# A change to a kernel

A Trainium2 kernel in raw Bass. Each change is traced through the code before it is run; then its result is given, and at the end why.

## The inputs

From the reference program:

~~~python
D_MODEL = 1024
BATCH = 1
SEQ = 512
DEPTH = 2
N_MIXERS = 2
ROPE_THETA = 500000.0
RMS_EPS = 1e-6
Q_BLOCK = 128
MLA_HEADS = 16
MLA_NOPE = 128
MLA_ROPE = 64
MLA_V = 128
MLA_QK = MLA_NOPE + MLA_ROPE
MLA_Q_LORA = 384
MLA_KV_LORA = 256
MLA_IN = MLA_Q_LORA + MLA_KV_LORA + MLA_ROPE + MLA_HEADS * MLA_V
NSA_HEADS = 16
NSA_GROUPS = 4
NSA_HPG = NSA_HEADS // NSA_GROUPS
NSA_DK = 96
NSA_DV = 64
NSA_ROT = NSA_DK // 4
CMP_LEN = 32
CMP_STRIDE = 16
SEL_LEN = 64
N_SELECT = 16
WINDOW = 512
NSA_Q_BLOCK = 64
SEL_FORCE = 1e4
NSA_SIZES = (NSA_HEADS * NSA_DK,
             NSA_GROUPS * NSA_DK, NSA_GROUPS * NSA_DV,
             NSA_GROUPS * NSA_DK, NSA_GROUPS * NSA_DV,
             NSA_GROUPS * NSA_DK, NSA_GROUPS * NSA_DV,
             3 * NSA_HEADS, NSA_HEADS * NSA_DV)
NSA_IN = sum(NSA_SIZES)
kernel_name = "hybrid_mla_nsa_gated_trunk"
_drawn_inputs = setup_inputs
def setup_inputs(seed: int = 0) -> dict:
    key = jax.random.key(seed)
    k = jax.random.split(key, 24)
    n_mla = (DEPTH + N_MIXERS - 1) // N_MIXERS
    n_nsa = (DEPTH + N_MIXERS - 2) // N_MIXERS
    def dense(kk, shape):
        return jax.random.normal(kk, shape, jnp.float32) * shape[-2] ** -0.5
    def gain(kk, shape):
        return 1.0 + 0.05 * jax.random.normal(kk, shape, jnp.float32)
    x = jax.random.normal(k[0], (BATCH, SEQ, D_MODEL), jnp.float32)
    offsets = jax.random.randint(k[1], (BATCH, 1), 0, 1024, dtype=jnp.int32)
    positions = offsets + jnp.arange(SEQ, dtype=jnp.int32)[None, :]
    return {
        "x": x,
        "positions": positions,
        "norm_g": gain(k[2], (DEPTH, D_MODEL)),
        "mla_w_in": dense(k[3], (n_mla, D_MODEL, MLA_IN)),
        "mla_g_cq": gain(k[4], (n_mla, MLA_Q_LORA)),
        "mla_w_uq": dense(k[5], (n_mla, MLA_Q_LORA, MLA_HEADS * MLA_QK)),
        "mla_g_ckv": gain(k[6], (n_mla, MLA_KV_LORA)),
        "mla_w_ukv": dense(k[7], (n_mla, MLA_KV_LORA, MLA_HEADS * (MLA_NOPE + MLA_V))),
        "mla_g_q": gain(k[8], (n_mla, MLA_QK)),
        "mla_g_k": gain(k[9], (n_mla, MLA_QK)),
        "mla_w_out": dense(k[10], (n_mla, MLA_HEADS * MLA_V, D_MODEL)),
        "nsa_w_in": dense(k[11], (n_nsa, D_MODEL, NSA_IN)),
        "nsa_g_q": gain(k[12], (n_nsa, NSA_DK)),
        "nsa_g_k": gain(k[13], (n_nsa, 3, NSA_DK)),
        "nsa_pe_k": 0.02 * jax.random.normal(k[14], (n_nsa, CMP_LEN, NSA_DK), jnp.float32),
        "nsa_w1_k": dense(k[15], (n_nsa, CMP_LEN * NSA_DK, NSA_DK)),
        "nsa_w2_k": dense(k[16], (n_nsa, NSA_DK, NSA_DK)),
        "nsa_pe_v": 0.02 * jax.random.normal(k[17], (n_nsa, CMP_LEN, NSA_DV), jnp.float32),
        "nsa_w1_v": dense(k[18], (n_nsa, CMP_LEN * NSA_DV, NSA_DV)),
        "nsa_w2_v": dense(k[19], (n_nsa, NSA_DV, NSA_DV)),
        "nsa_w_out": dense(k[20], (n_nsa, NSA_HEADS * NSA_DV, D_MODEL)),
    }
def setup_inputs(seed=0):
    import zlib
    import numpy as np
    out = dict(_drawn_inputs(seed))
    spreads = {}
    factors = {'norm_g': 3.798,
     'mla_g_cq': 8.0,
     'mla_g_ckv': 7.961,
     'mla_g_q': 8.0,
     'mla_g_k': 8.0,
     'nsa_g_q': 8.0,
     'nsa_g_k': 8.0,
     'nsa_pe_k': 8.0,
     'nsa_pe_v': 64.0}
    for name, (base, spread) in spreads.items():
        noise = np.random.default_rng([zlib.crc32(name.encode()), seed]).standard_normal(out[name].shape)
        drawn = base * np.exp(spread * noise) if base else spread * noise
        out[name] = __import__('jax').numpy.asarray(drawn.astype(out[name].dtype))
    for name, factor in factors.items():
        out[name] = (out[name] * factor).astype(out[name].dtype)
    return out
~~~

## The kernel

This version passes the check below. Parts that the changes do not touch are left out, as marked.

~~~python
from contextlib import ExitStack
import numpy as np
import concourse.bass as bass
from concourse import mybir
F32 = mybir.dt.float32
F32R = mybir.dt.float32r
BF16 = mybir.dt.bfloat16
I32 = mybir.dt.int32
ACT = mybir.ActivationFunctionType
ALU = mybir.AluOpType
AX = mybir.AxisListType
P = 128
SEQ, DM = 512, 1024
NT = SEQ // P
# ... lines 15 to 19 left out
H = 16
# ... lines 21 to 25 left out
ZZ = H * DV0
# ... lines 27 to 36 left out
QW = H * DK
# ... lines 38 to 43 left out
GW = 3 * H
Z1 = H * DV
# ... lines 46 to 70 left out
def trunk(nc, x, positions, inv_freq, norm_g, mla_w_in, mla_g_cq, mla_w_uq, mla_g_ckv, mla_w_ukv,
          mla_g_q, mla_g_k, mla_w_out, nsa_w_in, nsa_g_q, nsa_g_k, nsa_pe_k, nsa_w1_k, nsa_w2_k,
          nsa_pe_v, nsa_w1_v, nsa_w2_v, nsa_w_out, out):
    with ExitStack() as whole:
# ... lines 75 to 117 left out
        kT_lo = at_slab("kT_lo", 120, [DK, 2, G, SEQ], F32R)
        v_diag = at_slab("v_diag", 53, [P, G, NT, DV])
        kcT = at_slab("kcT", 57, [DK, 2, G, NC], F32R)
        with ExitStack() as layer:
            z_sb = at_slab("z_sb", 0, [P, NT, ZZ])
            with ExitStack() as ctx:
                place = lambda name, off, shape, dt=F32: nc.alloc_sbuf_tensor_at(name, shape, dt, offset=slab_at + 32 * KB + off)
                c_hi = place("c_hi", 0, [P, KQ + KKV, SEQ], F32R)
                c_lo = place("c_lo", 10 * KB, [P, KQ + KKV, SEQ], F32R)
                kpe_sb = place("kpe_sb", 20 * KB, [P, NT, ROPE])
                kpe_ms = place("kpe_ms", 21 * KB, [P, NT, 2])
                ms_x = place("ms_x", 21 * KB + 32, [P, NT])
                ms_c = place("ms_c", 21 * KB + 64, [P, NT, 2])
                negmax = place("negmax", 21 * KB + 128, [P, 2, NT])
                rowsum = place("rowsum", 21 * KB + 160, [P, 2, NT])
                rinv = place("rinv", 21 * KB + 192, [P, NT])
                ms_q = place("ms_q", 21 * KB + 224, [P, NT, 2])
                ms_k = place("ms_k", 21 * KB + 256, [P, NT])
                h_hi = place("h_hi", 22 * KB, [P, DM // P, SEQ], F32R)
                h_lo = place("h_lo", 38 * KB, [P, DM // P, SEQ], F32R)
                qn = place("qn", 22 * KB, [P, QRING, 2, WIDE])
                kv_sb = place("kv_sb", 38 * KB, [P, 4 * NT, WKV])
                c_sb = place("c_sb", 54 * KB, [P, NT, CC])
                junk_x = place("junk_x", 65 * KB, [P, DM])
                junk_c = place("junk_c", 69 * KB, [P, CQ])
                rot_pe = place("rot_pe", 71 * KB, [P, 4, NT, HALF0])
                pos_i = place("pos_i", 75 * KB, [P, NT + 1], I32)
                pos_f = place("pos_f", 75 * KB + 32, [P, NT + 1])
                freq = place("freq", 75 * KB + 64, [P, FREQS])
                ang = place("ang", 76 * KB, [P, (NT + 1) * FREQS])
                turns = place("turns", 77 * KB, [P, (NT + 1) * FREQS])
                red = place("red", 78 * KB, [P, (NT + 1) * FREQS])
                quarter = place("quarter", 79 * KB, [P, (NT + 1) * FREQS])
                g_rows = place("g_rows", 80 * KB, [32, P])
                warm = place("warm", 81 * KB, [P, P])
                zeros = place("zeros", 82 * KB, [P, NT * NC])
                HALF, NZ = CW // 2, ZZ // CW
                h_sum = [(place(f"h_sum_hi{n}", (80 + 8 * n) * KB, [P, KP, HALF], F32R),
                          place(f"h_sum_lo{n}", (84 + 8 * n) * KB, [P, KP, HALF], F32R)) for n in range(3)]
                h_part = [place(f"h_part{n}", (84 + 8 * n) * KB, [P, KP, HALF]) for n in range(3)]
                h_sum4 = place("h_sum4", 65 * KB, [P, KP, HALF])
                w_diff = place("w_diff", 76 * KB, [P, KP, HALF])
                wh_first = place("wh_first", 54 * KB, [P, KQ * WQ + KKV * WKV])
                qkT_hi = [place(f"qkT_hi{a}", (54 + 8 * a) * KB, [P, 4, SEQ], F32R) for a in range(2)]
                qkT_lo = [place(f"qkT_lo{a}", (70 + 8 * a) * KB, [P, 3, SEQ], F32R) for a in range(2)]
                kn = place("kn", 86 * KB, [P, QRING, WIDE])
                rot = place("rotq", 92 * KB, [P, 4, 2, HALF0])
                sq_junk = place("sq_junk", 93 * KB, [P, 2 * QK + NOPE])
                below = [place(f"below{a}", (76 + 8 * a) * KB, [P, SEQ]) for a in range(2)]
                prob = place("prob", 95 * KB, [P, 2, SEQ])
                probT = place("probT", 99 * KB, [P, 2, SEQ])
                pos_loaded, gains_loaded, rows_loaded, clear = (sem(n) for n in (
                    "pos_loaded", "gains_loaded", "rows_loaded", "clear"))
                x_in = [sem(f"x_in{t}") for t in range(NT)]
                made, g_turned, g_copied, x_turned, h_hi_made, h_lo_made = (sem(n) for n in (
                    "made", "g_turned", "g_copied", "x_turned", "h_hi_made", "h_lo_made"))
                table_ready, angle_step, x_squared, r_made = (sem(n) for n in (
                    "table_ready", "angle_step", "x_squared", "r_made"))
                a_landed = [sem(f"a_landed{s}") for s in range(2)]
                a_hi, a_lo, a_lo0, a_used, a_done, c_left = (sem(n) for n in (
                    "a_hi", "a_lo", "a_lo0", "a_used", "a_done", "cx_left"))
                c_squared, c_factor, c_turned, c_hi_made, c_lo_made = (sem(n) for n in (
                    "c_squared", "c_factor", "c_turned", "c_hi_made", "c_lo_made"))
                s_made, s_hi, s_lo = sem("s_made"), sem("s_hi"), sem("s_lo")
                t_made, z_hi, z_lo, z_used, z_copied, z_sum, dve_z = (sem(n) for n in (
                    "t_made", "z_hi", "z_lo", "z_used", "z_copied", "z_sum", "dve_z"))
                kpe_step, pool_a, tables_done = sem("kpe_step"), sem("pool_a"), sem("tables_done")
                head_w = lambda b: b[:, :, :].rearrange("p k c -> p (k c)")[:, 0:KQ * WQ + KKV * WKV]
                wh_hi, wh_lo = [head_w(b) for b in w_hi], [head_w(b) for b in w_lo]
                wh_raw = lambda p: (wh_first, head_w(w_raw[0]), head_w(w_raw[1]))[min(p, 2)]
                score_bank, pt_bank, o_bank = [bank[0], bank[1]], bank[2], bank[3]
                x_bank = [bank[6], bank[7]]
                wq_landed, wq_hi_made, wq_ready = sem("wq_landed"), sem("wq_hi_made"), sem("wq_ready")
                wk_landed, wk_hi_made, wk_ready = sem("wk_landed"), sem("wk_hi_made"), sem("wk_ready")
                q_done, q_squares, q_factors, q_scaled, q_rotated = (sem(n) for n in (
                    "q_done", "q_squares", "q_factors", "q_scaled", "q_rotated"))
                kv_done, k_squares, kv_out, k_factors, k_scaled, k_rotated = (sem(n) for n in (
                    "kv_done", "k_squares", "kv_out", "k_factors", "k_scaled", "k_rotated"))
                x_free = sem("x_free")
                x_done, x_hi = sem("x_done"), sem("x_hi")
# ... lines 198 to 204 stand in the diff
                kv_of = lambda m: bank[1] if m < 2 * NT and m % 2 else bank[5]
                k_tile = lambda s: s - KV0 if 0 <= s - KV0 < SLOTS0 else None
                x_tile = lambda s: s - T0 if 0 <= s - T0 < SLOTS0 else None
                q_weights = lambda s: (s + 12) // 8 if (s + 12) % 8 == 0 and (s + 12) // 8 < H // 2 else None
                k_weights = lambda s: (s + 10) // 4 if (s + 10) % 4 == 0 and (s + 10) // 4 < H else None
                wq_of = lambda w, k: w[:, k * WQ:(k + 1) * WQ]
                wkv_of = lambda w, k: w[:, KQ * WQ + k * WKV:KQ * WQ + (k + 1) * WKV]
                chunks = [(0, CC // 2), (CC // 2, CC // 2)] + [(CC + c * CW, CW) for c in range(ZZ // CW)]
                NCC = 2
                NB = 7 * NZ
                LATENT_AT = (8, 11, 13, 15, 17)
                at_raw = lambda r, c: w_raw[r][:, :, c * HALF:(c + 1) * HALF]
                in_ring = lambda ring, i: ring[i % 4 // 2][:, :, i % 2 * HALF:(i % 2 + 1) * HALF]
                w_block = [at_raw(0, 0), at_raw(0, 0), w_diff[:, :, :], at_raw(0, 1), at_raw(1, 0), at_raw(1, 1),
                           w_diff[:, :, :]]
                is_diff = lambda b: b in (1, 2, 3, 6)
                diffs = lambda i: 4 * (i // 7) + (0, 1, 2, 3, 3, 3, 4)[i % 7]
                h_half = lambda k, t: (h_hi[:, k * KP:(k + 1) * KP, t * HALF:(t + 1) * HALF],
                                       h_lo[:, k * KP:(k + 1) * KP, t * HALF:(t + 1) * HALF])
                h_block = [h_half(0, 0), h_sum[0], h_sum[1], h_sum[2], h_half(1, 0), h_half(0, 1), h_half(1, 1)]
                z_bank = lambda i: bank[i % 4 if i < NB - 2 else (3, 2)[i - NB + 2]]
                bank_user = lambda i: i - 4 if i < NB - 2 else i - (3, 5)[i - NB + 2]
                Z_STEPS = 7
                two = lambda b: b[:, :].rearrange("p (t c) -> p t c", t=2)
                def z_at(q, t, c):
                    return z_sb[:, 2 * t:2 * t + 2, q * CW + c * HALF:q * CW + (c + 1) * HALF]
                w_rows = mla_w_in[0].rearrange("(k p) c -> p k c", p=P)
                row = lambda ap: ap.rearrange("(a d) -> a d", a=1)
                o_hi = at_slab("o_hi", 86, [P, ZZ // P, SEQ], F32R)
                o_lo = at_slab("o_lo", 54, [P, ZZ // P, SEQ], F32R)
                h1_hi = at_slab("h1_hi", 0, [P, DM // P, SEQ], F32R)
                h1_lo = at_slab("h1_lo", 16, [P, DM // P, SEQ], F32R)
                sq = [at_slab(f"sq1_{b}", 58 + 1.5 * b, [P, G * DK]) for b in range(3)]
                rot1 = [at_slab(f"rot1_{b}", 62.5 + 0.75 * b, [P, 4, G, HALF1]) for b in range(2)]
                kcvc = at_slab("kcvc", 88, [P, NT, CVW])
                SLOTS = (G * SEQ + LCMP) // STRIDE
                ctv = at_slab("ctv", 64, [DV, STRIDE, SLOTS])
                PER = SEQ // STRIDE
                by_phase = lambda rows: rows.rearrange("d (m s) -> d s m", s=STRIDE)
                w1k = at_slab("w1k", 104, [DK, LCMP, DK])
                w1v = at_slab("w1v", 116, [DV, LCMP, DV])
                ctk = at_slab("ctk", 124, [DK, STRIDE, SLOTS])
                w2k, w2v = at_slab("w2k", 98.25, [DK, DK]), at_slab("w2v", 98.75, [DV, DV])
                pek, pev = at_slab("pek", 99, [LCMP, DK]), at_slab("pev", 99.5, [LCMP, DV])
                biask, biasv = at_slab("biask", 99.875, [DK, 1]), at_slab("biasv", 99.9375, [DV, 1])
                hidk, hidv = at_slab("hidk", 100, [DK, G, NC]), at_slab("hidv", 100.5, [DV, G, NC])
                vcmp, kcmp = at_slab("vcmp", 101, [NC, G, DV]), at_slab("kcmp", 102, [P, DK])
                mean = at_slab("mean1", 136, [P, 3 * NT * 2 + 1, G])
                ms_r = at_slab("ms_r", 136.5, [P, NT])
                junk_x1 = at_slab("junk_x1", 130, [P, DM])
                item, KCMP = [], 8
                for b, c0 in ((1, KS), (2, KW)):
                    for t in range(NT):
                        item.append((kvr[:, t, c0:c0 + G * DK], gk1[:, b, :], t, G))
                item.append((kcmp[:, :], gk1[:, 0, :], NT, 1))
                for g in range(G):
                    for t in range(NT):
                        item.append((qs[:, t, g * G * DK:(g + 1) * G * DK], gq1[:, :], t, G))
                m_landed = [sem(f"m_landed{b}") for b in range(2)]
                m_hi, m_lo, m_done, x1_left, n_left = (sem(n) for n in ("m_hi", "m_lo", "m_done", "x1_left", "n_left"))
                o_turned, o_hi_made, o_lo_made = sem("o_turned"), sem("o_hi_made"), sem("o_lo_made")
                x1_turned, h1_hi_made, h1_lo_made, x1_squared, r1_made = (sem(n) for n in (
                    "x1_turned", "h1_hi_made", "h1_lo_made", "x1_squared", "r1_made"))
                small_in, w1k_in, w1v_in, spread = sem("small_in"), sem("w1k_in"), sem("w1v_in"), sem("spread")
                pe_turned, pe_copied, kc_turned, kc_copied, vc_turned, vc_copied = (sem(n) for n in (
                    "pe_turned", "pe_copied", "kc_turned", "kc_copied", "vc_turned", "vc_copied"))
                hidk_done, hidv_done, bias_copied, hidden, cmp_done, cmp_out, cleared = (sem(n) for n in (
                    "hidk_done", "hidv_done", "bias_copied", "hidden", "cmp_done", "cmp_out", "cleared"))
                squared1, averaged1, factor1, scaled1, multiplied1, normed1 = (sem(n) for n in (
                    "squared1", "averaged1", "factor1", "scaled1", "multiplied1", "normed1"))
                kt_turned, kt_hi, kt_lo, gate_act, pool_m = (sem(n) for n in (
                    "kt_turned", "kt_hi", "kt_lo", "gate_act", "pool_m"))
                OUT_PIECES, OUT_J = 8, 4
                KV_CHUNKS, KV_W = 4, (2 * CVW + CVW + GW) // 4
                mid = [(mla_w_out[0], j * KP, c * CW, CW) for c in range(2) for j in range(OUT_J)]
                in_cols = ([(QW + c * KV_W, KV_W) for c in range(KV_CHUNKS)] + [(c * CW, CW) for c in range(QW // CW)]
                           + [(QW + KV_CHUNKS * KV_W + c * CW, CW) for c in range(Z1 // CW)])
                mid += [(nsa_w_in[0], j * KP, c0, width) for c0, width in in_cols for j in range(2)]
                NM, NIN = len(mid), len(in_cols)
                def sparse_attention():
# ... lines 285 to 339 left out
                    def tensor(pe):
# ... lines 341 to 416 left out
                        def compressed_scores(n):
                            a = n % 2
                            pe.wait_ge(q_lo, min(n + 2, H))
# ... lines 420 to 464 left out
                        def out_products():
                            for c in range(OC):
                                for j in range(2):
                                    pe.wait_ge(w_lo_made, 2 * c + j + 1)
                                    for t in range(NT):
                                        if c == 0 and j == 0 and t == NT - 1:
                                            pe.wait_ge(o_left, 2 * H - 1)
                                        if c == 1 and j == 0 and t == 0:
                                            pe.wait_ge(o_left, 2 * H)
                                            pe.wait_ge(cv_left, H)
# ... lines 475 to 484 left out
                        def attend():
                            turn_max(0)
                            for n in range(H):
                                more = n + 1 < H
# ... lines 489 to 529 left out
                    def scalar(act):
# ... lines 531 to 553 left out
                        def attend():
                            max_row(0)
                            for n in range(H):
                                exponential(n, 0)
                                exponential(n, 1)
                                if n + 1 < H:
                                    high(n + 1)
                                for u in range(2, U):
                                    if n + 1 == H and u == U - 1:
# ... lines 563 to 567 left out
                                if n + 1 < H:
# ... lines 569 to 576 left out
                    def gpsimd(pool):
# ... lines 578 to 583 left out
                        for n in range(H):
# ... lines 585 to 594 left out
                    def vector(dve):
# ... lines 596 to 662 left out
                        for n in range(H):
                            more = n + 1 < H
# ... lines 665 to 700 left out
                def _(sp):
# ... lines 702 to 762 left out
                    def mid_piece(g):
# ... lines 764 to 767 left out
                        if g == 1:
                            sp.wait_ge(wq_ready, H // 2)
                            sp.wait_ge(wk_ready, H)
# ... lines 771 to 776 left out
                    for s in range(KV0, SLOTS0):
# ... lines 778 to 800 left out
                def slots(step, first=KV0):
                    for s in range(first, SLOTS0 + 2):
                        step(s)
                @block.tensor
                def _(pe):
# ... lines 806 to 917 left out
                    def turn(m):
# ... lines 919 to 921 left out
                        pe.wait_ge(k_rotated, m + 1)
# ... lines 923 to 966 left out
                    def step(s):
                        if 0 <= s < SLOTS0:
# ... lines 969 to 973 left out
                        if s >= SLOTS0 - 2:
                            turn_o(s - SLOTS0 + 2)
                        if 2 <= s:
                            values(s - 2)
                        if 1 <= s <= SLOTS0:
# ... lines 979 to 981 left out
                    def turn_o(k):
                        if k == 0:
                            pe.wait_ge(q_scaled, H // 2 * NT)
                            pe.wait_ge(kv_out, SLOTS0)
# ... lines 986 to 1007 left out
                    def out_products():
                        for g in range(OUT_J):
                            pe.wait_ge(m_lo, g + 1)
                            for k in range(KP):
                                kt = g * KP + k
                                pe.wait_ge(o_lo_made, kt + 1)
                                for t in range(NT):
                                    if kt == 0 and t == NT - 1:
                                        pe.wait_ge(o_free, 4 * H + 1)
# ... lines 1017 to 1133 left out
                    slots(step, KV0 + 1)
# ... lines 1135 to 1138 left out
                def _(act):
# ... lines 1140 to 1175 left out
                        elif b == 0:
                            act.wait_ge(a_landed[0], 16 * (NCC + q + 1))
                        else:
                            act.wait_ge(a_landed[1], 16 * (NCC + q + 1))
                        nc.scalar.activation(in_ring(w_hi, i), w_block[b], ACT.Copy).then_inc(z_hi, 1)
                    def z_copy(q):
                        act.wait_ge(z_used, 7 * q + 1)
                        nc.scalar.activation(z_at(q, 0, 0), two(z_bank(7 * q)), ACT.Copy).then_inc(z_copied, 1)
                    def silu_z(q, t, c, step):
                        act.wait_ge(z_sum, Z_STEPS * q + step)
                        for u in range(2):
                            at = z_at(q, t, c)[:, u, :]
                            nc.scalar.activation(at, at, ACT.Silu, scale=ms_x[:, 2 * t + u:2 * t + u + 1])
                    def z_leave(p):
                        q, b = p // 7, p % 7
                        if b == 3:
                            silu_z(q, 1, 1, 3)
                        if b == 4:
                            silu_z(q, 0, 0, 5)
                        if b == 5:
                            silu_z(q, 0, 1, 6)
                        if b == 6:
                            silu_z(q, 1, 0, 7)
                    def c_square(j):
                        t, s = j // 3, j % 3
                        act.wait_ge(c_left, NT + t + 1)
                        if j:
                            act.wait_ge(c_squared, j)
                        c0, width, over, total = ((0, CQ, CQ, ms_c[:, t, 0:1]), (CQ, CKV, CKV, ms_c[:, t, 1:2]),
                                                  (CQ + CKV, ROPE, QK, kpe_ms[:, t, 1:2]))[s]
                        nc.scalar.activation(junk_c[:, 0:width], c_sb[:, t, c0:c0 + width], ACT.Square,
                                             scale=float(over) ** -0.5, accum_out=total).then_inc(c_squared, 1)
                    hi(0)
                    act.wait_ge(g_copied, 1)
                    for k in range(DM // P):
                        act.wait_ge(x_turned, k + 1)
                        nc.scalar.activation(h_hi[:, k, :], bank[k][:, :], ACT.Copy, scale=g_x[0][:, k:k + 1]
                                             ).then_inc(h_hi_made, 1)
                    hi(1)
                    for t in range(NT):
                        nc.scalar.activation(junk_x[:, :], x_sb[:, t, :], ACT.Square, scale=float(DM) ** -0.5,
                                             accum_out=ms_x[:, t:t + 1]).then_inc(x_squared, 1)
                        act.wait_ge(x_squared, t + 1)
                    act.wait_ge(table_ready, 1)
                    nc.scalar.activation(tsin[:, :, :].rearrange("p t f -> p (t f)"), red[:, :], ACT.Sin)
                    nc.scalar.activation(tcos[:, :, :].rearrange("p t f -> p (t f)"), quarter[:, :],
                                         ACT.Sin).then_inc(tables_done, 1)
                    hi(2)
                    hi(3)
                    sum_hi(0)
                    sum_hi(1)
                    block_hi(0)
                    sum_hi(2)
                    block_hi(1)
                    act.wait_ge(r_made, 1)
                    def split_q(p):
                        act.wait_ge(wq_landed, 16 * p + 16)
                        if p < 2:
                            act.wait_ge(z_used, NB - 2 + 2 * p)
                        if p > 1:
                            act.wait_ge(q_done, NT * (p - 1))
                        nc.scalar.activation(wh_hi[p % 2][:, 0:KQ * WQ], wh_raw(p)[:, 0:KQ * WQ], ACT.Copy).then_inc(wq_hi_made, 1)
                    def split_kv(n):
                        act.wait_ge(wk_landed, 16 * n + 16)
                        if n < 2:
                            act.wait_ge(z_used, NB - 2 + 2 * n)
                        if n > 1:
                            act.wait_ge(kv_done, NT * (n - 1))
                        nc.scalar.activation(wh_hi[n % 2][:, KQ * WQ:], wh_raw(n)[:, KQ * WQ:], ACT.Copy).then_inc(wk_hi_made, 1)
                    def q_stats(m):
                        act.wait_ge(q_done, m + 1)
                        if m:
                            act.wait_ge(q_squares, m)
                        for c in range(2):
                            last = nc.scalar.activation(sq_junk[:, c * QK:(c + 1) * QK], q_of(m)[:, c * QK:(c + 1) * QK], ACT.Square,
                                                        scale=float(QK) ** -0.5, accum_out=ms_q[:, m % NT, c:c + 1])
                        last.then_inc(q_squares, 1)
                    def kv_stats(m):
                        act.wait_ge(kv_done, m + 1)
                        if m:
# ... lines 1256 to 1261 stand in the diff
                            act.wait_ge(c_factor, 1)
                        nc.scalar.activation(kv_sb[:, m % (4 * NT), :], kv_of(m)[:, 0:WKV], ACT.Copy,
                                             scale=ms_c[:, m % NT, 1:2]).then_inc(kv_out, 1)
                    def high(m):
                        act.wait_ge(x_done, m + 1)
                        t = m % NT
                        nc.scalar.activation(qkT_hi[m // NT % 2][:, :, t * P:(t + 1) * P],
                                             x_bank[m % 2][:, :].rearrange("p (a t) -> p a t", a=4),
                                             ACT.Copy).then_inc(x_hi, 1)
                    def exponential(s):
                        act.wait_ge(max_done, s + 1)
                        a, i = s // NT % 2, s % NT
                        keys = (i + 1) * P
                        nc.scalar.activation(prob[:, i % 2, 0:keys], below[i % 2][:, 0:keys], ACT.Exp, scale=-1.0,
                                             bias=negmax[:, a, i:i + 1], accum_out=rowsum[:, a, i:i + 1]
                                             ).then_inc(exp_done, 1)
                    def probs_out(s):
                        act.wait_ge(t_done, s + 1)
                        i = s % NT
                        nc.scalar.activation(probT[:, i % 2, 0:(i + 1) * P], pt_bank[:, 0:(i + 1) * P],
                                             ACT.Copy).then_inc(pt_ready, 1)
                    def step(s):
                        if q_tile(s - 1):
                            q_stats(q_tile(s - 1))
                        if x_tile(s) is not None:
                            high(x_tile(s))
                        if k_tile(s):
                            kv_stats(k_tile(s))
                        if (q_weights(s) or 0) > 1:
                            split_q(q_weights(s))
                        if (k_weights(s) or 0) > 1:
                            split_kv(k_weights(s))
                        if 1 <= s <= SLOTS0 and s % NT != 3:
                            probs_out(s - 1)
                        if 0 <= s < SLOTS0:
                            exponential(s)
                        if s == 0:
                            z_leave(NB - 1)
                        if s == SLOTS0 - 7:
                            mid_high(0)
                        if s == SLOTS0 - 3:
                            mid_high(1)
                        if s >= SLOTS0 - 1:
                            o_high(s - SLOTS0 + 1)
                    def mid_high(g):
                        act.wait_ge(m_landed[g % 2], 16 * (g // 2 + 1))
                        if g < 2:
                            act.wait_ge(kv_done, NT * (H - 1 + g))
                            act.wait_ge(q_done, NT * (H // 2 - 1 + g))
                        else:
                            act.wait_ge(m_done, NT * (g - 1))
                        width = mid[g][3]
                        nc.scalar.activation(w_hi[g % 2][:, :, 0:width], w_raw[g % 2][:, :, 0:width],
                                             ACT.Copy).then_inc(m_hi, 1)
                    def o_high(k):
                        act.wait_ge(o_turned, k + 1)
                        nc.scalar.activation(o_hi[:, k, :], bank[4 + k % 4][:, :], ACT.Copy).then_inc(o_hi_made, 1)
                    def x1_high(k):
                        act.wait_ge(x1_turned, k + 1)
                        nc.scalar.activation(h1_hi[:, k, :], bank[4 + k % 4][:, :], ACT.Copy,
                                             scale=g_x[1][:, k:k + 1]).then_inc(h1_hi_made, 1)
                    def x1_square(t):
                        act.wait_ge(x1_left, NT + t + 1)
                        nc.scalar.activation(junk_x1[:, :], x_sb[:, t, :], ACT.Square, scale=float(DM) ** -0.5,
                                             accum_out=ms_r[:, t:t + 1]).then_inc(x1_squared, 1)
                        act.wait_ge(x1_squared, t + 1)
                    def leave(c, t):
                        act.wait_ge(m_done, NT * (OUT_PIECES + 2 * c + 1) + t + 1)
                        width, r = in_cols[c][1], ms_r[:, t:t + 1]
                        flat = lambda dst, d0, s0, s1: (dst[:, t, d0:d0 + s1 - s0], bank[t][:, s0:s1])
                        def spaced(d0, s0):
                            return (kvr[:, t, d0:d0 + G * DV1].rearrange("p (g d) -> p g d", g=G)[:, :, 0:DV],
                                    bank[t][:, s0:s0 + G * DV].rearrange("p (g d) -> p g d", g=G))
                        k0, k1 = 2 * KV_W - CVW, 3 * KV_W - CVW
                        s_end, w_start = G * DK - k0, G * (DK + DV) - k0
                        w_end = G * (2 * DK + DV) - k1
                        parts = {0: [flat(kcvc, 0, 0, KV_W)],
                                 1: [flat(kcvc, KV_W, 0, CVW - KV_W), flat(kvr, 0, CVW - KV_W, KV_W)],
                                 2: [flat(kvr, k0, 0, s_end), spaced(VS, s_end), flat(kvr, KW, w_start, KV_W)],
                                 3: [flat(kvr, KW + KV_W - w_start, 0, w_end), spaced(VW, w_end),
# ... lines 1342 to 1452 left out
                def _(pool):
# ... lines 1454 to 1496 left out
                    def k_factor(m):
# ... lines 1498 to 1503 left out
                        nc.gpsimd.tensor_tensor(kn[:, m % QRING, 0:2 * ROPE].rearrange("p (c d) -> p c d", c=2),
                                                kpe_sb[:, t:t + 1, :].to_broadcast([P, 2, ROPE]),
                                                at.unsqueeze(1).to_broadcast([P, 2, ROPE]), ALU.mult).then_inc(k_rotated, 1)
# ... lines 1507 to 1568 left out
                def _(dve):
# ... lines 1570 to 1795 left out
                    def step(s):
                        if 0 <= s < SLOTS0:
# ... lines 1798 to 1802 left out
                        if 1 <= s <= SLOTS0 and s % NT == 3:
                            probs_out(s - 1)
                        if s == T0:
# ... lines 1806 to 1816 left out
                        if s >= SLOTS0 - 1:
                            o_low(s - SLOTS0 + 1)
# ... lines 1819 to 1953 left out
~~~

## The check

Each version is built for the chip and then run in the instruction-level simulator with its race detector on. The run must end, and the outputs must be finite and agree with the reference within bounds. A version can fail by a data race, a semaphore race, a deadlock, NaN or inf, wrong values, a read of memory that it has not written, or a refusal by the build. The simulator fills memory that was never written with NaN and refuses most reads of bytes that still belong to an earlier tile.

## Change 1, to the kernel above

~~~diff
--- before.py
+++ after.py
@@ -198,7 +198,7 @@
                 s_done, max_done, exp_done = sem("s_done"), sem("max_done"), sem("exp_done")
                 t_done, pt_ready, pv_done, o_free = sem("t_done"), sem("pt_ready"), sem("pv_done"), sem("o_free")
                 dve_sem, pool_sem = sem("dve_o_mla"), sem("pool_o_mla")
-                SLOTS0, KV0, T0 = H * NT, -8, -4
+                SLOTS0, KV0, T0 = H * NT, -8, -3
                 q_at = {KV0 + m if m < NT else 2 * m - 10: m for m in range(H // 2 * NT)}
                 q_tile = q_at.get
                 q_of = lambda m: bank[(4, 0, 3, 2)[m]] if m < NT else bank[4]
@@ -1256,6 +1256,7 @@
                             act.wait_ge(k_squares, m)
                         if m >= NT:
                             act.wait_ge(k_scaled, m - NT + 1)
+                            act.wait_ge(k_rotated, m - NT + 1)
                         nc.scalar.activation(sq_junk[:, 2 * QK:], kv_of(m)[:, 0:NOPE], ACT.Square,
                                              scale=float(QK) ** -0.5, accum_out=ms_k[:, m % NT:m % NT + 1]).then_inc(k_squares, 1)
                         if m == 0:
~~~

### Trace

1. Hunk 1 alters `T0` from -4 to -3 in `SLOTS0, KV0, T0 = H * NT, -8, -3`. It moves `x_tile = lambda s: s - T0 if 0 <= s - T0 < SLOTS0 else None`, and every use of `T0`, such as the vector step's `if s == T0:`. It touches `x_bank` (banks 6 and 7), `qkT_hi`, `qkT_lo` and the semaphores `x_done`, `x_hi`, `x_free`.
Hunk 2 adds `act.wait_ge(k_rotated, m - NT + 1)` to `kv_stats` on the scalar engine, under `if m >= NT`. It touches no buffer itself; the neighbouring writes go to `sq_junk`, `ms_k` and `kv_sb`.

2. Slot arithmetic: SLOTS0 = 16*4 = 64. Tile m is now transposed at s = m-3, so tile 0 at -3, tile 3 at 0, tile 63 at 60. Before, tile 3 was at -1 and tile 63 at 59. Score slot s = 0 (head 0, row block i = 0) uses keys `(i + 1) * P` = 128, so causally slot i needs only key tiles 0..i of its head. Slot s therefore needs tile s, which is made at slot s-3. For head n, slot 4n+i needs tile 4n+i. The data exist three slots ahead of use.

3. Does any engine wait for a tile that comes later in its own queue? Scalar `step(s)` does `high(x_tile(s))`, which is tile s+3, before `exponential(s)`. `exponential(0)` waits `max_done >= 1`, needing scores 0 from tiles 0 only, or tiles 0..3 if a whole-head wait is used; `high(3)` at s = 0 precedes it in queue order. On the tensor queue the order inside `step` is not printed between `if 0 <= s < SLOTS0:` and the turn, nor is the score wait. A score wait for slot s+1 would still find tile s+1 made earlier.

4. Does the later turn overwrite live `qkT_hi`? `qkT_hi[m // NT % 2]` alternates by head. Tile 8 (head 2, buffer 0) comes at s = 5, while head 0 scores end at slot 3. Before it came at s = 4. Moving later relaxes this reuse.

5. `turn(m)` waits `k_rotated, m + 1`. Tile m of keys is produced at `k_tile` slot m-8: stats for m at s = m-8, transposition at s = m-3. The distance grows from 4 to 5. How deep are the rings between? `qn` and `kn` are `[P, QRING, ...]`; `QRING`'s value is left out. `kn` spans 86 KB to 92 KB, where `rot` begins; `WIDE` columns of 4 bytes, 2 * ROPE + NOPE = 256 elements = 1024 bytes, gives QRING at most 6. So `kn[:, m % QRING]` for tile m+QRING reuses the slot of tile m.

6. Can the ring reuse then close a cycle? k_scaled/k_rotated for tile m+QRING must come after tile m has been turned. Take scalar at slot s: `high(s + 3)` first, then `kv_stats(s + 8)`. Its old wait is `k_scaled >= s + 5`, that is tile s+4 scaled. The new wait is `k_rotated >= s + 5`, that is tile s+4 rotated. Tile s+4 reuses the slot of tile s-2 under a six-deep ring; tile s-2 was turned at slot s-5. That turn is behind, so no cycle comes from here.

7. Who makes `k_rotated` for tile s+4? `k_factor(m)` on Pool ends with `.then_inc(k_rotated, 1)`, reading `kpe_sb` and a factor `at` derived from tile m's statistics. Tile s+4's `kv_stats` ran at scalar slot s-4, so its inputs exist. First trip: m = 4 at s = -4 waits `k_rotated >= 1`, tile 0, whose stats precede at s = -8 or the prologue. Last trip: m = 63 at s = 55 waits 60 of 64. Reachable.

8. Why the new wait? `ms_k[:, m % NT]` is rewritten by tile m+4; Pool's rotated read of a factor may use it. The added wait orders Pool's read of tile m before that write, so it only adds an order. `k_rotated` is incremented by Pool in tile order; a threshold m-3 names one producer.

9. End of the loop: x tile 63 is now at s = 60 rather than 59. Banks 6 and 7 are also used by `turn_o`: `o_high(k)` reads `bank[4 + k % 4]`. `turn_o(0)` runs at s = 62, `turn_o(1)` at 63. k = 2 at 64 uses bank 6, k = 3 at 65 bank 7. Tile 63 uses `x_bank[1]` = bank 7 at slot 60; scalar `high(63)` at s = 60 and the low read come before later outputs. Scalar `probs_out(s - 1)` and `exponential` thereafter follow in queue, and scores 63 need tile 63's split, so tensor cannot reach values(62) at 64 without it.

10. Other overlays: `o_lo` at slab 54 KB covers 54+32 KB = up to 86, and `qkT_hi` buffers sit at slab 32+54 = 86 KB and 94, under `o_hi` at 86. `o_high(0)` at s = 63 writes slab 86 to 88, inside `qkT_hi0`, which held head 14; its last scores are slot 59. `mid_high(0)` at s = 57 waits `kv_done >= 60`, `q_done >= 28`, untouched. `turn_o(0)` waits `q_scaled` and `kv_out >= 64`, also untouched.

11. Start: banks 6, 7 and `below` share regions with z work; a later first turn relaxes that. `x_tile(-4)` no longer exists; `slots(step, KV0 + 1)` still reaches s = -3. `if s == T0:` in Vector now runs at -3, with its body left out, so its relation to the first low part moves together with it.

12. The riskiest point is the tensor ordering of turns against ring reuse in the hidden lines. With Q tiles, `q_at` gives q tile m at 2m-10, each covering two heads; q tile 4 (heads 2,3) at s = -2 reuses `qn` ring slot 0 if QRING is 4. Its previous occupant, q tile 0, serves k tiles 0 and 4 (heads 0 and 1, block 0). Tile 4 is turned at s = 1, formerly 0. Scalar `q_stats(4)` at s = -1 waits only for `q_done`. Does anything then wait for q tile 4 scaled before slot 1?

13. `qn`, `[P, QRING, 2, WIDE]`, has room from 22 KB to 38 KB: 16 KB over 2*1024 = 2048 bytes gives QRING up to 8, though `kn` limits it to 6. The Vector scaling at its slot would wait for turn 4; if queued before `max` work of slots feeding turn 4, a cycle would arise. Its slot is unprinted, so the Trainium skill and the printed lines settle nothing there.

14. Forecast: no printed line yields a fault. The riskiest new access is the later turn of tile 4 against `qn` reuse; the printed chain of waits, `x_done` and `k_rotated`, only gains slack elsewhere. A hang through the ring is the leading alternative; a pass is more probable.

Verdict before the run: it passes the check (chance of passing: 62 in 100).

### Result

The version passed the check. It also gave the right result on a Trainium2 chip.

## Why change 1 passed

A near version failed with a data race:

~~~text
RaceCondition: Single-core race (core 0)
WRITE(ms_k_67) without proper synchronization with prior op READ(ms_k_67) which is Pool instruction #26, but this WRITE is only synchronized with Pool instructions through #25.
Prior Instruction I-9005 :  PL TensorTensor wait:S[k_factors]>=1 out=[dt.float32@kn_102_set:[[1536, 128], [1, 128]]] in=[dt.float32@kpe_sb_59_set:[[256, 128], [0, 2], [1, 64]], dt.float32@ms_k_67_set:[[4, 128], [0, 2], [0, 64]]] op=AluOpType.mult  update:S[k_rotated]++1
[cut]
~~~

From that version to this one:

~~~diff
--- before.py
+++ after.py
@@ -1257,4 +1257,5 @@
                         if m >= NT:
                             act.wait_ge(k_scaled, m - NT + 1)
+                            act.wait_ge(k_rotated, m - NT + 1)
                         nc.scalar.activation(sq_junk[:, 2 * QK:], kv_of(m)[:, 0:NOPE], ACT.Square,
                                              scale=float(QK) ** -0.5, accum_out=ms_k[:, m % NT:m % NT + 1]).then_inc(k_squares, 1)
~~~

The easiest place to break is `ms_k[:, m % NT]`. Scalar's `kv_stats(m)` overwrites a column that Pool's `k_rotated` multiply reads for tile m-4. The message's write is to `ms_k`, and the Pool read waits `k_factors` >= 1, so the tile is likely 0 and the unnamed writer likely `kv_stats(4)`.

With `T0` = -4, `high(x_tile(s))` stood ahead of `kv_stats(k_tile(s))` in the scalar step. At s = -4 it was `high(0)`, waiting `x_done` >= 1, and `turn(0)` waits `k_rotated` >= 1. That chain (the `x_done` increment is not printed) protected the passing kernel.

With `T0` = -3, `x_tile(-4)` is None. In general `kv_stats(m)` at s = m-8 now follows `high(m-5)`, not `high(m-4)`: one tile too few. The message shows that the read was left uncovered: it is Pool instruction #26, and the write is synchronized only through #25 (these numbers count Pool instructions, not tiles). `k_scaled` did not cover that Pool read.

The new line `act.wait_ge(k_rotated, m - NT + 1)` waits for exactly tile m-4's multiply. It cannot hang at the first trip, since tile 0's rotation needs nothing from `kv_stats(4)`. The deciding rule, from the message: a write must be ordered after the last read by another engine. Simulator and chip both ran this version correctly.

The trace in hindsight. Step 8 decided it: it orders Pool's read before the `ms_k` rewrite. It never saw that the `T0` shift had removed the old order through `high`.

Step 14 is false: the chain "only gains slack elsewhere". At s = m-8 the `high` ahead of `kv_stats(m)` fell from tile m-4 to m-5.

Step 12 is false: `q_stats(4)` "waits only for `q_done`"; it also waits `q_squares` >= 4.

Step 11 is too wide in "banks 6, 7 ... share regions with z work" as far as the z products go: `z_bank` picks only banks 0 to 3.

Steps 5, 12 and 13 rested on the unprinted `QRING` and vector lines, step 9 on the unprinted score waits. The pass settles the doubt about a `qn` hang.

To carry over. When a slot offset in a software pipeline is shifted, list which buffer reuses were ordered only through the moved step's waits, and check that a wait, direct or through a chain of waits, still covers the last reader on each other engine.
